# A change to a kernel

A Trainium2 kernel in raw Bass. Each change is traced through the code before it is run; then its result is given, and at the end why.

## The inputs

From the reference program:

~~~python
D_MODEL = 1024
BATCH = 1
SEQ = 128
DEPTH = 2
DEC_BATCH = 1
DEC_SEQ = 256
PAST_LEN = 128
GRID_W = 64
N_HEADS = 8
N_KV_HEADS = 4
HEAD_DIM = 64
KV_GROUP = N_HEADS // N_KV_HEADS
ROPE_THETA = 10000.0
Q_BLOCK = 128
ATTN_Q_W = N_HEADS * HEAD_DIM
ATTN_KV_W = N_KV_HEADS * HEAD_DIM
GMLP_GROUPS = 4
GMLP_CHUNK = 128
GMLP_GROUP_W = 128
GMLP_W = GMLP_GROUPS * GMLP_GROUP_W
DN_HEADS = 4
DN_DK = 128
DN_DV = 128
DN_W = DN_HEADS * DN_DV
DN_CHUNK = 64
CONV_K = 5
N_DIR = 2
N_BRANCH = 3
BRANCH_W = 512
IN_SIZES = (ATTN_Q_W, ATTN_KV_W, ATTN_KV_W, GMLP_W, GMLP_W, 3 * DN_W, N_DIR * DN_HEADS, N_DIR * DN_HEADS, DN_W, N_BRANCH * D_MODEL)
IN_W = sum(IN_SIZES)
FFN_DIM = 2816
N_EXPERTS = 8
TOP_K = 2
EXPERT_DIM = 1408
N_MOD = 6
EPS = 1e-6
kernel_name = 'hybrid_diffusion_prefix_trunk_step'
~~~

The reference program's inputs, by name, type and shape:

~~~text
x_prompt: float32 [1, 128, 1024]
x_sample: float32 [1, 256, 1024]
cache_attn_k: float32 [1, 2, 128, 4, 64]
cache_attn_v: float32 [1, 2, 128, 4, 64]
state_delta: float32 [1, 2, 2, 4, 128, 128]
c: float32 [1, 1024]
c_ctx: float32 [1024]
ada_w: float32 [2, 1024, 6144]
ada_b: float32 [2, 6144]
norms: float32 [2, 4, 1024]
w_in: float32 [2, 1024, 7184]
qk_norm: float32 [2, 2, 64]
gmlp_norm: float32 [2, 512]
gmlp_ws: float32 [2, 4, 128, 128]
gmlp_bs: float32 [2, 4, 128]
dn_conv: float32 [2, 5, 1536]
dn_a_log: float32 [2, 2, 4]
dn_dt_bias: float32 [2, 2, 4]
dn_norm: float32 [2, 128]
w_branch: float32 [2, 3, 512, 1024]
w_out: float32 [2, 1024, 1024]
ffn_w_gate: float32 [1, 1024, 2816]
ffn_w_up: float32 [1, 1024, 2816]
ffn_w_down: float32 [1, 2816, 1024]
moe_router: float32 [1, 1024, 8]
moe_w_gate: float32 [1, 8, 1024, 1408]
moe_w_up: float32 [1, 8, 1024, 1408]
moe_w_down: float32 [1, 8, 1408, 1024]
~~~

## The kernel

This version passes the check below. Parts that the changes do not touch are left out, as marked.

~~~python
import math
from contextlib import ExitStack
import numpy as np
import concourse.bass as bass
from concourse import mybir
F32 = mybir.dt.float32
F32R = mybir.dt.float32r
BF16 = mybir.dt.bfloat16
U32 = mybir.dt.uint32
I32 = mybir.dt.int32
ALU = mybir.AluOpType
ACT = mybir.ActivationFunctionType
AX = mybir.AxisListType
P = 128
D = 1024
KT = D // P
DEPTH = 2
CTX, LAT = 128, 256
TOK = CTX + LAT
NT = TOK // P
# ... lines 21 to 25 left out
FFN = 2816
NE, ED = 8, 1408
EPS = 1e-6
TOP_K, SLOTS = 2, P
NI = 1 + (TOP_K * TOK + (NE - 1) * (SLOTS - 1)) // SLOTS + 1
MIN_ITEMS = TOP_K * TOK // SLOTS
FG, FE = FFN // P, ED // P
C_QA, C_KA, C_U, C_V, C_DN, C_BA, C_Z, C_GATE = 0, 512, 1024, 1536, 2048, 3584, 3600, 4112
NSLOT = 4
SLOT = 4096
# ... lines 36 to 59 left out
def constants():
# ... lines 61 to 79 left out
    parts += [i <= j, np.tile(np.arange(P) + 1.0, (P, 1)), np.tile((e[None] < e[:, None]).reshape(1, -1), (P, 1)),
              np.tile(np.arange(NI), (P, 1))]
    return np.ascontiguousarray(np.concatenate([np.asarray(x, np.float32) for x in parts], 1))
NRES = 5 * P + 128 + 2 + 3 + NE
NMASK = 2 * len(LEVELS) * P
NROUTE = 2 * P + NE * NE + NI
NCST = NRES + NMASK + NROUTE
def build(nc, cst_d, x_prompt, x_sample, cache_k, cache_v, state_in, c, c_ctx, ada_w, ada_b, norms, w_in, qk_norm,
# ... lines 88 to 90 left out
    with ctx:
        def sb(name, n, dt=F32):
            return ctx.enter_context(nc.sbuf_tensor(name, [P, n], dt))
# ... lines 94 to 96 left out
        def sb_at(name, n):
            t = sb(name, n)
            place[name] = nc.sbuf_base - 4 * n
            return t
        def upper(name, where, first, n):
            return nc.alloc_sbuf_tensor_at(name, [P, n], F32R, offset=place[where] + 4 * first)
        ring = sb_at("ring", NSLOT * SLOT)
        H = sb_at("hT", KT * TOK)
# ... lines 105 to 111 stand in the diff
        rows = sb("rowsT", 64 + 96 + 24 + 120)
        modv = sb("modv", DEPTH * 96)
        sm = sb("small", 768)
        def v3(ap, a):
            return ap.rearrange("p (a b) -> p a b", a=a)
        hT, xT = v3(H[:, :], KT), v3(RX[:, 0:KT * TOK], KT)
        yT = v3(RX[:, 3072:6144], KT)
        sqT, sqP = v3(GT[:, 0:3072], KT), v3(CV[:, 0:3072], KT)
        gates = v3(GT[:, :], 24)
        pre = v3(GT[:, 0:12 * CROW], 12)
        dsq = v3(GT[:, 12 * CROW:12 * CROW + 8 * COUT], 8)
        cv = v3(CV[:, :], 12)
        vtok = CV[:, 8 * COUT:8 * COUT + 1536].rearrange("p (t h e) -> p t h e", t=NT, h=DNH)
        ktok = KK_[:, :].rearrange("p (t h e) -> p t h e", t=NT, h=DNH)
        oT = OT[:, :].rearrange("p (b k n) -> p b k n", b=3, k=4)
# ... lines 127 to 130 left out
        iota8 = cst[:, 773:773 + NE]
# ... lines 132 to 144 left out
        wsT = OT[:, 3072:3584]
        ggain = OT[:, 3584:4096]
        qkgain = OT[:, 4096:4224]
        asq = v3(OT[:, 0:2304], NT)
        kcache, vcache = GT[:, 8192:8448], GT[:, 8448:8704]
        wsraw = v3(GT[:, 8704:9216], 4)
        gsc = GT[:, 7168:7680]
        rt = [GT[:, 384 * i:384 * (i + 1)].rearrange("p (h a q) -> p h a q", h=12, a=2) for i in range(4)]
# ... lines 153 to 157 left out
        osum = v3(OT[:, 3072:4608], NT)
        zs = v3(CV[:, 0:1536], NT)
        merged = v3(CV[:, 1536:4608], KT)
        btmp = [RX[:, 6144 + 384 * i:6528 + 384 * i] for i in range(3)]
        sgb = v3(RX[:, 6144:6912], 2)
        ringS = upper("ring_split", "ring", 0, NSLOT * SLOT)
        hT_hi = v3(upper("hT_hi", "work", 7168, KT * TOK)[:, :], KT)
        hT_lo = v3(upper("hT_lo", "hT", 0, KT * TOK)[:, :], KT)
        hid_hi = v3(upper("hid_hi", "gates", 0, FG * TOK)[:, :], FG)
# ... lines 167 to 193 stand in the diff
        def small(n):
            off[0] += n
            assert off[0] <= 768
            return sm[:, off[0] - n:off[0]]
# ... lines 198 to 204 stand in the diff
        ass, amx, anm, ars = small(36), small(24), small(24), small(24)
        vss, oss = small(3), small(12)
        m8, i8, i8f = small(24), small(24), small(24)
        oh0, oh1, comb = (v3(small(24), NT) for _ in range(3))
        baw = OT[:, 4224:4352]
        dngain = sb("dngain", DK)
        rs = sb("rstd", TOK)
        rtw = sb("routerw", KT * NE)
        B = [ctx.enter_context(nc.psum_tensor(f"bank{i}", [P, 512], F32)) for i in range(8)]
        s_slot = [sem(f"slot{i}_full") for i in range(NSLOT)]
# ... lines 215 to 225 stand in the diff
            if PER[name] * layer + n > 0:
                eng.wait_ge(S[name], PER[name] * layer + n)
        def linker(eng, step):
            n = [0]
            def link(ins):
                n[0] += 1
                ins.then_inc(step, 1)
                eng.wait_ge(step, n[0])
# ... lines 234 to 245 left out
        M_GU, M_DN, M_SLOT = 6, 4, 5
# ... lines 247 to 261 left out
        def freed(eng, unit):
# ... lines 263 to 265 left out
            if kind == "ada":
                eng.wait_ge(ada_mm, at[0] + 1)
            elif kind == "w":
                layer, i = at
                if i < 14:
                    wait(eng, "proj_mm", layer, WIN_END[i])
                elif i < 18:
                    wait(eng, "br_mm", layer, 2 * (i - 13))
                else:
                    wait(eng, "wo_mm", layer, 4 * (i - 17))
            elif at[0] < FF_GU:
                eng.wait_ge(gu_u, 2 * (at[0] + 1))
            else:
                eng.wait_ge(down_mm, at[0] - FF_GU + 1)
        FF_LOOP = 4
        def ff_arrived(eng, j, it):
            u = at_ring("ff", j)
            eng.wait_ge(s_slot[slot(u)], full(u) + ((full(u + 2 * FF_LOOP) - full(u)) * it if it is not None else 0))
        def ff_parts(j):
            u = at_ring("ff", j)
            r0, h0 = slot(u) * SLOT, slot(u + 1) * SLOT
            n, parts = (KT * 256, 2) if j < FF_GU else (FG * P, 1)
            return [(ring[:, r0 + g * n:r0 + (g + 1) * n], ringS[:, h0 + g * n:h0 + (g + 1) * n],
# ... lines 289 to 299 stand in the diff
            return ots_full if j % M_SLOT == M_SLOT - 1 else s_slot[slot(U_MOE + j % M_SLOT)]
        def m_full(j, i):
            s = j % M_SLOT
            at_start = 0 if s == M_SLOT - 1 else full(U_MOE + s - NSLOT)
            here = m_dmas(s) + (m_dmas(s + M_SLOT) if j >= M_SLOT else 0)
            return 16 * (m_dmas(s) + m_dmas(s + M_SLOT)) * i + at_start + 16 * here
        block = ctx.enter_context(nc.Block())
        @block.sync
        def _(sp):
            def load(unit, dst, src):
                sp.dma_start(dst, src).then_inc(s_slot[slot(unit)], 16)
            sp.dma_start(cst[:, :], cst_d[:, 0:NRES]).then_inc(cst_in, 16)
            xtok = v3(RX[:, 3072:6144], NT)
            sp.dma_start(xtok[:, 0], x_prompt[0]).then_inc(x_in, 16)
            sp.dma_start(xtok[:, 1:3], x_sample[0].rearrange("(t p) n -> p t n", p=P)).then_inc(x_in, 16)
            for u, (kind, *at) in enumerate(order):
                if u == 1:
                    sp.wait_ge(rows_in, 96)
                if kind == "w" and at[1] == 4:
                    wait(sp, "xn", at[0], 1)
                    wait(sp, "sq", at[0], 1)
                    sp.dma_start(xpark.rearrange("p (k n) -> p k n", k=KT), xT).then_inc(parked, 16)
# ... lines 322 to 339 left out
                elif at[0] < FF_GU:
                    d = ring[:, slot(u) * SLOT:(slot(u) + 1) * SLOT].rearrange("p (g k n) -> p g k n", g=2, k=KT)
# ... lines 342 to 347 left out
            def moe_load(e, j):
                ex = slice(0, 1) if e is None else bass.ds(e, 1)
                if j < M_GU:
                    n = 256 if j < M_GU - 1 else P
                    d = m_place(j)[:, 0:16 * n].rearrange("p (g k n) -> p g k n", g=2, k=KT)
                    for g, w in enumerate((moe_g, moe_u)):
                        src = w[0, ex, :, 256 * j:256 * j + n].rearrange("a (k p) n -> p (a k) n", p=P)
                        sp.dma_start(d[:, g], src).then_inc(m_sem(j), 16)
                else:
                    n0 = 256 * (j - M_GU)
                    src = moe_d[0, ex, :, n0:n0 + 256].rearrange("a (k p) n -> p (a k) n", p=P)
                    sp.dma_start(m_place(j)[:, 0:FE * 256].rearrange("p (k n) -> p k n", k=FE), src).then_inc(m_sem(j), 16)
            for j in range(4):
                freed(sp, U_MOE + j)
                moe_load(None, j)
# ... lines 363 to 381 stand in the diff
                sp.wait_ge(xo_ev, 2 * t + 2)
                dst = y_prompt[0] if t == 0 else y_sample[0, (t - 1) * P:t * P, :]
                sp.dma_start(dst, v3(GT[:, 0:3072], NT)[:, t]).then_inc(y_out, 16)
            sp.wait_ge(y_out, 16 * NT)
        @block.gpsimd
        def _(pool):
# ... lines 388 to 399 left out
            for layer in range(DEPTH):
                wait(pool, "x_new", layer, 0)
                for dst, src in ((v3(baw, KT), w_in[layer, :, C_BA:C_BA + 16].rearrange("(k p) n -> p k n", p=P)),
# ... lines 403 to 407 left out
                    pool.dma_start(dst, src).then_inc(lw_in, 16)
# ... lines 409 to 458 left out
                        pool.wait_ge(st_out, 32 * (layer + 1))
                        for d in range(2):
                            pool.dma_start(state[:, d], state_in[0, layer, d].rearrange("h k e -> k h e")).then_inc(st_in, 16)
                wait(pool, "s_or", layer, 6)
                wait(pool, "s_st", layer, 12)
                wait(pool, "oc_mm", layer, 3)
# ... lines 465 to 470 stand in the diff
        @block.tensor
        def _(pe):
            mm = nc.tensor.matmul
            def tr(out, in_):
                return nc.tensor.transpose(out, in_, ident)
# ... lines 476 to 480 left out
            for i in range(4):
                tr(B[0][:, i * P:(i + 1) * P], st[:, i]).then_inc(rt_mm, 1)
            pe.wait_ge(x_in, 32)
            xtok = v3(RX[:, 3072:6144], NT)
            for t in range(NT):
                for half in range(2):
                    for k in range(4):
                        last = tr(B[2 + 2 * t + half][:, k * P:(k + 1) * P], xtok[:, t, (4 * half + k) * P:(4 * half + k + 1) * P])
# ... lines 489 to 532 left out
            for layer in range(DEPTH):
# ... lines 534 to 562 left out
                for j in range(8):
                    if j >= 2:
                        wait(pe, "droot", layer, j - 1)
                    mm(B[2 + j % 2][:, 0:COUT], ones, dsq[:, j], start=True, stop=True).then_inc(S["dst"], 1)
                token_tiles(layer, T_UV + 3, unit(6))
                wait(pe, "g_ok", layer, 1)
                for t in range(NT):
                    c0 = 32 * t
# ... lines 571 to 616 left out
                def scores(i):
# ... lines 618 to 623 left out
                    mm(B[2 + i % 2][:, 0:P if t == 0 else TOK], q, keys, start=True, stop=True).then_inc(S["at_s"], 1)
# ... lines 625 to 803 left out
                def gate_up(j, it=None):
                    first = 2 * j + (2 * FF_LOOP * it if it is not None else 0)
                    parts = [(v3(hi, KT), v3(lo, KT)) for _, hi, lo in ff_parts(j)]
                    for r in range(2):
                        for g, (done, used) in enumerate(((gu_g, gu_s), (gu_u, gu_h))):
# ... lines 809 to 812 left out
                            hi, lo = parts[g]
                            split_product(B[2 * g + r][:, 0:TOK], lambda k: hi[:, k, r * P:(r + 1) * P],
                                          lambda k: lo[:, k, r * P:(r + 1) * P], hT_hi, hT_lo, KT).then_inc(done, 1)
                if layer == 0:
# ... lines 817 to 824 left out
                    for m in range(8):
# ... lines 826 to 829 left out
                        (_, hi, lo), = ff_parts(j)
                        split_product(B[4 + m % 2][:, 0:TOK], lambda k: v3(hi, FG)[:, k], lambda k: v3(lo, FG)[:, k],
                                      hid_hi, hid_lo, FG).then_inc(down_mm, 1)
                else:
                    pe.wait_ge(ada_cp, 2 * ADA_U)
                    for t in range(NT):
                        for k in range(KT):
                            last = mm(B[6][:, NE * t:NE * (t + 1)], hT[:, k, t * P:(t + 1) * P], v3(rtw[:, :], KT)[:, k],
                                      start=k == 0, stop=k == KT - 1)
                    last.then_inc(rl_mm, 1)
                    for n in range(2 * NT):
                        t, half = divmod(n, 2)
                        for k in range(4):
                            last = tr(B[H_BANK[n]][:, k * P:(k + 1) * P], hT[:, 4 * half + k, t * P:(t + 1) * P])
                        last.then_inc(ht_mm, 1)
                    pe.wait_ge(rl_ok, 1)
                    pe.wait_ge(route_in, 16)
                    for t in range(NT + 1):
                        c0 = 32 + NE * t
                        for a in range(min(t + 1, NT)):
# ... lines 850 to 862 stand in the diff
                        for m in range(KT):
                            pe.wait_ge(sc_ad, KT * i + (m if m else 1))
# ... lines 865 to 903 stand in the diff
            wait(pe, "x_new", DEPTH, 0)
            for t in range(NT):
                for half in range(2):
                    for k in range(4):
                        last = tr(B[2 + 2 * t + half][:, k * P:(k + 1) * P], xT[:, 4 * half + k, t * P:(t + 1) * P])
                    last.then_inc(xo_mm, 1)
        @block.scalar
        def _(act):
            go = nc.scalar.activation
            link = linker(act, act_step)
            def copy(out, in_):
                return go(out, in_, ACT.Copy)
            act.wait_ge(rt_ev, 4)
            go(rows[:, 160:176], rows[:, 160:176], ACT.Silu).then_inc(sc_ok, 1)
            for t in range(NT):
                for half in range(2):
                    act.wait_ge(xt_mm, 2 * t + half + 1)
                    copy(xT[:, 4 * half:4 * half + 4, t * P:(t + 1) * P], v3(B[2 + 2 * t + half][:, :], 4)).then_inc(xt_ev, 1)
            def square(src, dst):
                go(dst, src, ACT.Square).then_inc(S["sq"], 1)
# ... lines 924 to 934 left out
            def ada_copy(n, b, buf):
                act.wait_ge(ada_mm, n + 1)
                copy(ada_rows(n, buf), B[b + n % 2][0:2, :]).then_inc(ada_ev, 1)
            act.wait_ge(xt_ev, 2 * NT)
            for layer in range(DEPTH):
# ... lines 940 to 956 left out
                for j in range(12):
                    wait(act, "proj_mm", layer, j + 1)
                    copy(pre[:, j, 2:2 + CTX], B[j % 2][:, 0:CTX])
                    copy(pre[:, j, CTX + 6:CTX + 6 + LAT], B[j % 2][:, CTX:TOK]).then_inc(S["proj_ev"], 1)
# ... lines 961 to 963 left out
                for t in range(NT):
                    wait(act, "proj_mm", layer, T_A + t + 1)
                    for a in range(2):
                        src = B[(T_A + t) % 2][:, 256 * a:256 * a + 256].rearrange("p (b c d) -> p b c d", b=2, c=2)
                        dst = qkv[:, t, 256 * a:256 * a + 256].rearrange("p (c b d) -> p b c d", b=2, c=2)
# ... lines 969 to 983 left out
                wait(act, "conv", layer, 12)
# ... lines 985 to 988 left out
                go(GT[:, 12 * CROW:12 * CROW + 8 * COUT], CV[:, 0:8 * COUT], ACT.Square).then_inc(S["dsq"], 1)
                for j in range(8):
                    wait(act, "dst", layer, j + 1)
# ... lines 992 to 1007 left out
                for i in range(6):
                    wait(act, "kvt_mm", layer, i + 1)
                    dst = vtok[:, i] if i < 3 else ktok[:, i - 3]
                    copy(dst, v3(B[(5, 6, 7, 2, 3, 4)[i]][:, :], 4)).then_inc(S["kvt_ev"], 1)
                for i in range(6):
                    wait(act, "tr_mm", layer, i + 1)
                    if i < 3:
                        copy(qTt[:, :, i * P:(i + 1) * P], v3(B[2 + i][:, :], 4)).then_inc(S["tr_ev"], 1)
                    elif i < 5:
                        copy(kTt[:, :, 256 * (i - 3):256 * (i - 2)], v3(B[2 + i][:, :], 2)).then_inc(S["tr_ev"], 1)
                    else:
                        copy(wsT, B[7][:, :]).then_inc(S["tr_ev"], 1)
                for t in range(NT):
                    wait(act, "b_t", layer, t + 1)
                    copy(oT[:, 1, :, t * P:(t + 1) * P], v3(B[5 + t][:, :], 4)).then_inc(S["b_ev"], 1)
                n_at = NT * HEADS
                for i in range(n_at + 3):
# ... lines 1025 to 1033 left out
                    if 1 <= i <= n_at:
# ... lines 1035 to 1039 left out
                        copy(PTb[:, j % 2, 0:w], B[4 + j % 2][:, 0:w]).then_inc(S["at_pt"], 1)
                    if i >= 10 and i % 8 == 2:
                        t = i // 8 - 1
                        wait(act, "at_pv", layer, 8 * (t + 1))
                        copy(oT[:, 0, :, t * P:(t + 1) * P], v3(B[6 + t % 2][:, :], 4)).then_inc(S["at_o"], 1)
# ... lines 1045 to 1050 left out
                for pair in range(3):
# ... lines 1052 to 1058 left out
                    for s in range(1, len(LEVELS)):
                        gate()
                        for d in range(2):
                            wait(act, "d_w", layer, 10 * pair + 2 * (s - 1) + d + 1)
                            copy(dn(d, B_W), v3(B[2 + 3 * d][:, :], 4)).then_inc(S["d_we"], 1)
                    for d in range(2):
                        wait(act, "d_uw", layer, 2 * pair + d + 1)
                        copy(dn(d, B_VU), v3(B[2 + 3 * d][:, :], 4))
                        copy(dn(d, B_KW), v3(B[3 + 3 * d][:, :], 4)).then_inc(S["d_uwe"], 1)
# ... lines 1068 to 1072 left out
                go(RX[:, 6144:7680], OT[:, 3072:4608], ACT.Square).then_inc(S["oc_sq"], 1)
# ... lines 1074 to 1076 left out
                go(GT[:, :], GT[:, :], ACT.Sigmoid).then_inc(S["gsig"], 1)
                wait(act, "oc_mm", layer, 3)
                for t in range(NT):
                    copy(oT[:, 2, :, t * P:(t + 1) * P], v3(B[2 + t][:, :], 4)).then_inc(S["oc_ev"], 1)
                ada_copy(at["oc"][0], 6, KK_)
                for m in range(8):
                    wait(act, "wo_mm", layer, m + 1)
                    copy(yT[:, m], B[m % 2][:, 0:TOK]).then_inc(S["wo_ev"], 1)
# ... lines 1085 to 1100 left out
                if layer == 0:
                    def upper_parts(j, it=None):
# ... lines 1103 to 1105 left out
                        for raw, hi, _ in ff_parts(j):
                            copy(hi, raw).then_inc(w_hi, 1)
# ... lines 1108 to 1112 left out
                    copy(hT_hi[:, 0:4], hT[:, 0:4]).then_inc(hs_a, 1)
                    upper_parts(0)
                    unit(0)
                    with act.Fori(0, 2) as it:
                        for j in range(1, 1 + FF_LOOP):
                            unit(j, it)
                    for j in range(1 + 2 * FF_LOOP, FF_GU):
                        unit(j)
                    for m in range(1, 8):
# ... lines 1122 to 1151 stand in the diff
                for n in at["n4"]:
                    ada_copy(n, 6, ada_buf)
            for t in range(NT):
                for half in range(2):
                    act.wait_ge(xo_mm, 2 * t + half + 1)
                    copy(v3(GT[:, 0:3072], NT)[:, t, 512 * half:512 * (half + 1)], B[2 + 2 * t + half][:, :]).then_inc(xo_ev, 1)
        @block.vector
        def _(dve):
# ... lines 1160 to 1169 left out
            for i, (lo, n) in enumerate(((0, 64), (64, 96), (160, 24), (184, 120))):
                dve.wait_ge(rt_mm, 4)
                v.tensor_copy(rows[:, lo:lo + n], B[0][:, i * P:i * P + n]).then_inc(rt_ev, 1)
# ... lines 1173 to 1176 left out
            def ada_take(n, b):
                layer, i = divmod(n, ADA_U)
                dve.wait_ge(ada_t, n + 1)
                dst = mod[:, layer].rearrange("p a k s -> p (a k) s")[:, 4 * i:4 * i + 4]
                v.tensor_tensor(dst, v3(B[b + n % 2][:, 0:8], 4), bc(adab[:, layer, 4 * i:4 * i + 4], 2), ALU.add).then_inc(ada_cp, 1)
# ... lines 1182 to 1210 left out
            for layer in range(DEPTH):
# ... lines 1212 to 1219 left out
                for j in range(12):
# ... lines 1221 to 1227 left out
                    ins.then_inc(S["conv"], 1)
# ... lines 1229 to 1302 left out
                for pair in range(3):
# ... lines 1304 to 1331 left out
                    for step in range(2):
                        for d in range(2):
# ... lines 1334 to 1337 left out
                            v.tensor_tensor(dn(d, B_VN)[r], dn(d, B_VU)[r], v3(B[2 + 3 * d][r, :], 4), ALU.subtract).then_inc(S["s_vn"], 1)
# ... lines 1339 to 1382 left out
                def hidden(idx, r):
                    dve.wait_ge(gu_s, idx + 1)
                    dve.wait_ge(gu_u, idx + 1)
                    hi, lo = (x[:, bass.ds(idx, 1)].rearrange("p a n -> p (a n)") for x in (hid_hi, hid_lo))
                    v.tensor_tensor(hidf[:, r], B[2 + r][:, 0:TOK], sgb[:, r], ALU.mult).then_inc(gu_f, 1)
                    dve.wait_ge(gu_f, idx + 1)
                    v.tensor_copy(hi, hidf[:, r]).then_inc(gu_hi, 1)
                    dve.wait_ge(gu_hi, idx + 1)
                    v.tensor_tensor(lo, hidf[:, r], hi.bitcast(F32), ALU.subtract).then_inc(gu_h, 1)
                def lower_parts(j, it=None):
                    for g, (raw, hi, lo) in enumerate(ff_parts(j)):
                        dve.wait_ge(w_hi, ff_part(j, it, g))
                        v.tensor_tensor(lo, raw, hi.bitcast(F32), ALU.subtract).then_inc(w_lo, 1)
# ... lines 1396 to 1399 left out
                if layer == 0:
                    wait(dve, "h_v", layer, 8)
                    link(v.tensor_copy(hT_hi[:, 4:8], hT[:, 4:8]))
                    v.tensor_tensor(hT_lo[:, 4:8], hT[:, 4:8], hT_hi[:, 4:8].bitcast(F32), ALU.subtract).then_inc(hs_ok, 1)
                    dve.wait_ge(hs_a, 1)
                    v.tensor_tensor(hT_lo[:, 0:4], hT[:, 0:4], hT_hi[:, 0:4].bitcast(F32), ALU.subtract).then_inc(hs_ok, 1)
# ... lines 1406 to 1418 left out
                else:
# ... lines 1420 to 1428 left out
                    v.tensor_tensor(m8[:, 1::8], m8[:, 1::8], m8[:, 0::8], ALU.subtract).then_inc(rl_c, 1)
# ... lines 1430 to 1434 left out
                    for t in range(NT):
                        for j, (oh, pk) in enumerate(((oh0, sel), (oh1, picked))):
                            c0 = 8 * t + j
                            v.tensor_scalar(oh[:, t], iota8, i8f[:, c0:c0 + 1], m8[:, c0:c0 + 1], ALU.is_equal, ALU.mult)
                            last = v.tensor_scalar(pk[:, t], iota8, i8f[:, c0:c0 + 1], None, ALU.is_equal)
# ... lines 1440 to 1442 left out
                    for half in range(2):
                        v.memset(ytok[:, 512 * half:512 * (half + 1)], 0.0).then_inc(yt_ok, 1)
                    v.memset(scatT, 0.0).then_inc(wt_ev, 1)
                    dve.wait_ge(rk_mm, 1)
                    v.tensor_tensor(rank, v3(B[6][:, 32:56], NT), sel, ALU.mult)
                    link(v.tensor_copy(cnt, B[6][:, 56:64]))
                    link(v.tensor_scalar(nit, cnt, 0.0, None, ALU.is_gt))
                    for n in range(1, NT):
                        link(v.scalar_tensor_tensor(nit, cnt, float(SLOTS * n), nit, ALU.is_gt, ALU.add))
                    link(v.tensor_scalar(nit[:, 0:1], nit[:, 0:1], 1.0, None, ALU.max))
                    link(v.tensor_tensor(tri8, before, nit.unsqueeze(1).to_broadcast([P, NE, NE]), ALU.mult))
                    link(v.tensor_reduce(e_lo, tri8, AX.X, ALU.add))
                    link(v.tensor_tensor(e_hi, e_lo, nit, ALU.add))
                    lo, hi = (x.unsqueeze(1).to_broadcast([P, NI, NE]) for x in (e_lo, e_hi))
                    v.tensor_tensor(own, lo, bc(item, NE), ALU.is_le)
                    link(v.tensor_tensor(own2, hi, bc(item, NE), ALU.is_gt))
                    link(v.tensor_tensor(own, own, own2, ALU.mult))
# ... lines 1460 to 1466 stand in the diff
                    link(v.tensor_scalar(it_lo, it_lo, float(SLOTS), None, ALU.mult))
                    own4 = own.unsqueeze(2).to_broadcast([P, NI, NT, NE])
                    link(v.tensor_tensor(oprod, own4, rank.unsqueeze(1).to_broadcast([P, NI, NT, NE]), ALU.mult))
                    link(v.tensor_reduce(it_rank, oprod, AX.X, ALU.add))
                    v.tensor_tensor(it_rank, it_rank, bc(it_lo, NT), ALU.subtract)
                    link(v.tensor_tensor(oprod, own4, comb.unsqueeze(1).to_broadcast([P, NI, NT, NE]), ALU.mult))
                    link(v.tensor_reduce(it_comb, oprod, AX.X, ALU.add))
                    def of_item(x, i):
                        ap = x[:, bass.ds(i, 1)].rearrange("p a t -> p (a t)")
                        return ap.unsqueeze(2).to_broadcast([P, NT, SLOTS])
                    def choose(i):
                        v.tensor_tensor(esel, slot1.unsqueeze(1).to_broadcast([P, NT, SLOTS]), of_item(it_rank, i),
                                        ALU.is_equal).then_inc(sel_ok, 1)
                    def add_up(i):
                        dve.wait_ge(sc_ad, KT * i + 1)
# ... lines 1482 to 1502 stand in the diff
                for n in at["n4"]:
                    ada_take(n, 6)
_INS = ["x_prompt", "x_sample", "cache_attn_k", "cache_attn_v", "state_delta", "c", "c_ctx", "ada_w", "ada_b", "norms", "w_in",
        "qk_norm", "gmlp_norm", "gmlp_ws", "gmlp_bs", "dn_conv", "dn_a_log", "dn_dt_bias", "dn_norm", "w_branch", "w_out",
        "ffn_w_gate", "ffn_w_up", "ffn_w_down", "moe_router", "moe_w_gate", "moe_w_up", "moe_w_down"]
_OUTS = [(1, CTX, D), (1, LAT, D), (1, DEPTH, CTX, KVH, HD), (1, DEPTH, CTX, KVH, HD), (1, DEPTH, 2, DNH, DK, DK)]
def kernel(**inputs):
# ... lines 1510 to 1523 left out
    return tuple(r.results[0][f"out_{i}"] for i in range(len(_OUTS)))
~~~

## The check

Each version is built for the chip and then run in the instruction-level simulator with its race detector on. The run must end, and the outputs must be finite and agree with the reference within bounds. A version can fail by a data race, a semaphore race, a deadlock, NaN or inf, wrong values, a read of memory that it has not written, or a refusal by the build. The simulator fills memory that was never written with NaN and refuses most reads of bytes that still belong to an earlier tile. The race detector takes semaphore waits and drains, with what follows from them, as order. Queue order serves between TensorE's matmuls and transposes, except in the row-tile case below; on another engine it does not order a compute instruction's write after an earlier compute instruction's read, whatever the distance. It also counts as data races, when nothing orders them, two engines on one PSUM bank and 32-partition quadrant, reads included; two matmuls from different row tiles of one tiling mode into one bank and quadrant; and two Pool instructions in which different Q7 cores both read or both write the same 16 partitions, the cores being counted from each operand's start partition. A wait on an engine's compute instruction covers its earlier compute instructions. Most reads of SBUF or PSUM bytes last written under another tensor's name are refused, padding included.

## Change 1, to the kernel above

~~~diff
--- before.py
+++ after.py
@@ -105,7 +105,7 @@
         GT = sb_at("gates", 24 * TOK)
         CV = sb_at("conv", 12 * COUT)
         KK_ = sb("ktok", NT * 512)
-        OT = sb("oT", 12 * TOK)
+        OT = sb_at("oT", 12 * TOK)
         RX = sb_at("work", 10240)
         cst = sb("cst", NRES)
         lmask = sb("lmask", 2 * len(LEVELS) * P, BF16)
@@ -167,27 +167,39 @@
         hid_lo = v3(upper("hid_lo", "conv", 0, FG * TOK)[:, :], FG)
         hidf = v3(GT[:, FG * TOK:FG * TOK + 2 * TOK], 2)
         ada_buf = RX[:, 6144:7168]
-        m_off = [0]
+        m_off = [0, 0]
         def gt(n):
             m_off[0] += n
             assert m_off[0] <= 9216
             return GT[:, m_off[0] - n:m_off[0]]
-        ehid, xg = v3(gt(FE * SLOTS), FE), v3(gt(KT * SLOTS), KT)
+        def gt_split(name, n):
+            m_off[0] += n
+            assert m_off[0] <= 9216
+            return upper(name, "gates", m_off[0] - n, n)[:, :]
+        def kk(n):
+            m_off[1] += n
+            assert m_off[1] <= NT * 512
+            return KK_[:, m_off[1] - n:m_off[1]]
+        xg_hi, xg_lo = (v3(gt_split(f"xg_{p}", KT * SLOTS), KT) for p in ("hi", "lo"))
+        ehid_hi, ehid_lo = (v3(gt_split(f"ehid_{p}", FE * SLOTS), FE) for p in ("hi", "lo"))
+        ehid = v3(gt(2 * 256), 2)
         ytok, scatT = gt(D), gt(TOK)
         esel, wsel = v3(gt(NT * SLOTS), NT), v3(gt(NT * SLOTS), NT)
-        esg = v3(gt(4 * P), 2)
+        esg = v3(gt(2 * 256), 2)
         route = gt(NROUTE)
+        it_rank, it_comb = v3(gt(NI * NT), NI), v3(gt(NI * NT), NI)
         tri, slot1 = route[:, 0:P], route[:, P:2 * P]
         before, item = v3(route[:, 2 * P:2 * P + NE * NE], NE), route[:, 2 * P + NE * NE:NROUTE]
-        sel2 = gt(NT * NE).rearrange("p (t e) -> p t e", t=NT), gt(NT * NE).rearrange("p (t e) -> p t e", t=NT)
-        rank = v3(gt(NT * NE), NT)
-        cnt, nit, e_lo, e_hi = (gt(NE) for _ in range(4))
-        tri8 = v3(gt(NE * NE), NE)
-        own, own2 = v3(gt(NI * NE), NI), v3(gt(NI * NE), NI)
-        it_e, it_lo = gt(NI), gt(NI)
-        oprod = gt(NI * NT * NE).rearrange("p (i t e) -> p i t e", i=NI, t=NT)
-        it_rank, it_comb = v3(gt(NI * NT), NI), v3(gt(NI * NT), NI)
-        h2tok = v3(CV[:, 0:3072], NT)
+        sel2 = tuple(kk(NT * NE).rearrange("p (t e) -> p t e", t=NT) for _ in range(2))
+        rank = v3(kk(NT * NE), NT)
+        cnt, nit, e_lo, e_hi = (kk(NE) for _ in range(4))
+        tri8 = v3(kk(NE * NE), NE)
+        own, own2 = v3(kk(NI * NE), NI), v3(kk(NI * NE), NI)
+        it_e, it_lo = kk(NI), kk(NI)
+        oprod = kk(NI * NT * NE).rearrange("p (i t e) -> p i t e", i=NI, t=NT)
+        w_upper = upper("w_upper_a", "work", 6144, SLOT), upper("w_upper_b", "conv", 0, SLOT)
+        otS = upper("oT_split", "oT", 0, SLOT)
+        h2tok = v3(H[:, :], NT)
         def ada_rows(n, buf):
             return buf[0:2, 512 * (n % 2):512 * (n % 2 + 1)]
         off = [0]
@@ -198,7 +210,7 @@
         ba = v3(small(48), NT)
         beta, gg, t1, t2, beg, edec, eg = (v3(small(24), NT) for _ in range(7))
         gcs = v3(small(24), NT)
-        table = small(NI + 1).bitcast(I32)
+        table = small(NI + 2).bitcast(I32)
         gm = small(48).rearrange("p (t c n) -> p t c n", t=NT, c=2)
         egl = small(48).rearrange("p (t c n) -> p t c n", t=NT, c=2)
         expa, dtb = small(8), small(8)
@@ -215,11 +227,11 @@
         S = {n: sem(n) for n in PER}
         (cst_in, mask_in, rows_in, x_in, bf_ok, rt_mm, rt_ev, sc_ok, xt_mm, xt_ev, ada_mm, ada_ev, ada_t, ada_cp, mod_ok, lw_in, cache_in, dn_in, parked,
          unparked, kv_out, st_out, st_in, y_out, gu_g, gu_u, gu_s, gu_f, gu_hi, gu_h, hs_a, hs_ok, w_hi, w_lo, down_mm, down_ev, rl_mm, rl_c, rl_e, rl_ok, rk_mm, tbl_ok, ht_mm, ht_ev, route_in,
-         ots_full, mg_mm, msg_ok, mh_ok, wsel_ok, sel_ok, ga_mm, ga_ev, wt_mm, wt_ev, dn_mm, yt_ok, sc_mm, sc_ad,
+         ots_full, mw_hi, mv_lo, mp_lo, th_mm, hh_ok, hl_ok, ga_lo, mg_mm, msg_ok, mh_ok, wsel_ok, sel_ok, ga_mm, ga_ev, wt_mm, wt_ev, dn_mm, yt_ok, sc_mm, sc_ad,
          xo_mm, xo_ev, sp_turn, act_step, dve_step, pool_step) = (sem(n) for n in (
             "cst_in mask_in rows_in x_in bf_ok rt_mm rt_ev sc_ok xt_mm xt_ev ada_mm ada_ev ada_t ada_cp mod_ok lw_in cache_in dn_in parked "
             "unparked kv_out st_out st_in y_out gu_g gu_u gu_s gu_f gu_hi gu_h hs_a hs_ok w_hi w_lo down_mm down_ev rl_mm rl_c rl_e rl_ok rk_mm tbl_ok ht_mm ht_ev route_in "
-            "ots_full mg_mm msg_ok mh_ok wsel_ok sel_ok ga_mm ga_ev wt_mm wt_ev dn_mm yt_ok sc_mm sc_ad "
+            "ots_full mw_hi mv_lo mp_lo th_mm hh_ok hl_ok ga_lo mg_mm msg_ok mh_ok wsel_ok sel_ok ga_mm ga_ev wt_mm wt_ev dn_mm yt_ok sc_mm sc_ad "
             "xo_mm xo_ev sp_turn act_step dve_step pool_step").split())
         H_BANK = (0, 1, 3, 4, 5, 7)
         def wait(eng, name, layer, n):
@@ -289,11 +301,43 @@
                      ringS[:, r0 + g * n:r0 + (g + 1) * n]) for g in range(parts)]
         def ff_part(j, it, g):
             return 2 * FF_LOOP * it + 2 * j + g + 1 if it is not None else 2 * min(j, FF_GU) + max(j - FF_GU, 0) + g + 1
-        def m_place(j):
+        def m_place(j, split=False):
             if j % M_SLOT == M_SLOT - 1:
-                return OT[:, 0:SLOT]
+                return (otS if split else OT)[:, 0:SLOT]
             k = slot(U_MOE + j % M_SLOT)
-            return ring[:, k * SLOT:(k + 1) * SLOT]
+            return (ringS if split else ring)[:, k * SLOT:(k + 1) * SLOT]
+        M_HALF = 2
+        G_IT, D_IT = M_HALF * M_GU, M_HALF * M_DN
+        def m_shape(j):
+            return (2, KT, 256 if j < M_GU - 1 else P) if j < M_GU else (1, FE, 256)
+        def m_tiles(j, h):
+            k = m_shape(j)[1]
+            return range(0, (k + 1) // 2) if h == 0 else range((k + 1) // 2, k)
+        def m_view(ap, j):
+            g, k, n = m_shape(j)
+            return ap[:, 0:g * k * n].rearrange("p (g k n) -> p g k n", g=g, k=k)
+        def m_half(ap, j, h):
+            ks = m_tiles(j, h)
+            return m_view(ap, j)[:, :, ks.start:ks.stop].rearrange("p g k n -> p g (k n)")
+        def m_used(eng, j, h, i):
+            if j < M_GU:
+                eng.wait_ge(mg_mm, G_IT * i + M_HALF * j + h + 1)
+            else:
+                eng.wait_ge(dn_mm, D_IT * i + M_HALF * (j - M_GU) + h + 1)
+        def m_upper(act, j, h, i):
+            if h == 0:
+                act.wait_ge(m_sem(j), m_full(j, i))
+            nc.scalar.activation(m_half(w_upper[j % 2], j, h), m_half(m_place(j), j, h), ACT.Copy).then_inc(mw_hi, 1)
+        def m_lower(eng, op, j, h, i, done):
+            eng.wait_ge(mw_hi, M_HALF * (M_GU + M_DN) * i + M_HALF * j + h + 1)
+            op.tensor_tensor(m_half(m_place(j, True), j, h), m_half(m_place(j), j, h), m_half(w_upper[j % 2], j, h).bitcast(F32),
+                             ALU.subtract).then_inc(done, 1)
+        V_IT, POOL_U = M_HALF * 8, (M_GU, M_GU + 1)
+        def m_split(pe, j, h, i):
+            if j in POOL_U:
+                pe.wait_ge(mp_lo, M_HALF * (len(POOL_U) * i + (j - M_GU)) + h + 1)
+            else:
+                pe.wait_ge(mv_lo, V_IT * i + M_HALF * (j if j < M_GU else j - len(POOL_U)) + h + 1)
         def m_dmas(j):
             return 2 if j < M_GU else 1
         def m_sem(j):
@@ -363,19 +407,17 @@
             wait(sp, "br_mm", 1, 8)
             moe_load(None, 4)
             for j in range(M_SLOT, M_GU + M_DN):
-                sp.wait_ge(mg_mm, j - M_SLOT + 1)
+                m_used(sp, j - M_SLOT, 1, 0)
                 moe_load(None, j)
             sp.wait_ge(tbl_ok, 1)
             n_items = sp.value_load(table[0:1, NI:NI + 1], min_val=MIN_ITEMS, max_val=NI - 1)
             with sp.Fori(1, n_items) as i:
                 e = sp.value_load(table[0:1, bass.ds(i, 1)], min_val=0, max_val=NE - 1)
                 for j in range(M_GU + M_DN):
-                    if j == 0:
-                        sp.wait_ge(mg_mm, M_GU * i)
-                    elif j < M_SLOT:
-                        sp.wait_ge(dn_mm, M_DN * i + (j - M_DN))
+                    if j < M_SLOT:
+                        m_used(sp, j + M_SLOT, 1, i - 1)
                     else:
-                        sp.wait_ge(mg_mm, M_GU * i + (j - M_SLOT + 1))
+                        m_used(sp, j - M_SLOT, 1, i)
                     sp.sem_inc(sp_turn, 1)
                     moe_load(e, j)
             for t in range(NT):
@@ -465,6 +507,12 @@
                 pool.dma_start(xT, xpark.rearrange("p (k n) -> p k n", k=KT)).then_inc(unparked, 16)
             wait(pool, "br_ev", 1, 8)
             pool.dma_start(route, cst_d[:, NRES + NMASK:NCST]).then_inc(route_in, 16)
+            pool.wait_ge(tbl_ok, 1)
+            n_items = pool.value_load(table[0:1, NI:NI + 1], min_val=MIN_ITEMS, max_val=NI - 1)
+            with pool.Fori(0, n_items) as i:
+                for j in POOL_U:
+                    for h in range(M_HALF):
+                        m_lower(pool, nc.gpsimd, j, h, i, mp_lo)
             pool.wait_ge(unparked, 16 * DEPTH)
             pool.wait_ge(kv_out, 32 * DEPTH)
             pool.wait_ge(st_out, 32 * DEPTH)
@@ -850,13 +898,12 @@
                             last = mm(B[6][:, c0:c0 + NE], tri if a == t else ones, sel2[0][:, a], start=a == 0,
                                       stop=a == min(t, NT - 1))
                     last.then_inc(rk_mm, 1)
-                    def gather():
-                        for m in range(KT):
+                    def gather(half):
+                        for m in range(4 * half, 4 * half + 4):
                             for t in range(NT):
-                                last = mm(B[4 + m // 4][:, (m % 4) * P:(m % 4 + 1) * P], h2tok[:, t, m * P:(m + 1) * P], esel[:, t],
+                                last = mm(B[4 + half][:, (m % 4) * P:(m % 4 + 1) * P], h2tok[:, t, m * P:(m + 1) * P], esel[:, t],
                                           start=t == 0, stop=t == NT - 1)
-                            if m % 4 == 3:
-                                last.then_inc(ga_mm, 1)
+                        last.then_inc(ga_mm, 1)
                     def scatter(i):
                         pe.wait_ge(yt_ok, 2 * i + 2)
                         pe.wait_ge(wt_ev, i + 1)
@@ -865,39 +912,52 @@
                             mm(B[6 + m % 2][:, 0:TOK], ytok[:, m * P:(m + 1) * P], scatT, start=True, stop=True).then_inc(sc_mm, 1)
                     pe.wait_ge(ht_ev, 2 * NT)
                     pe.wait_ge(sel_ok, 1)
-                    gather()
+                    gather(0)
+                    gather(1)
+                    def product(out, j, h, x_hi, x_lo):
+                        hi, lo = m_view(w_upper[j % 2], j), m_view(m_place(j, True), j)
+                        n_k = m_shape(j)[1]
+                        for k in m_tiles(j, h):
+                            mm(out, x_hi[:, k], hi[:, :, k], start=k == 0, stop=False)
+                            mm(out, x_hi[:, k], lo[:, :, k], start=False, stop=False)
+                            last = mm(out, x_lo[:, k], hi[:, :, k], start=False, stop=k == n_k - 1)
+                        return last
+                    def turn_hidden(j, i):
+                        pe.wait_ge(mh_ok, M_GU * i + j + 1)
+                        if j >= 2:
+                            pe.wait_ge(hl_ok, M_GU * i + j - 1)
+                        for m in range(m_shape(j)[2] // P):
+                            last = tr(B[2 + j % 2][:, m * P:(m + 1) * P], ehid[:, j % 2, m * P:(m + 1) * P])
+                        last.then_inc(th_mm, 1)
                     n_items = pe.value_load(table[0:1, NI:NI + 1], min_val=MIN_ITEMS, max_val=NI - 1)
                     with pe.Fori(0, n_items) as i:
-                        pe.wait_ge(ga_ev, 2 * i + 2)
+                        pe.wait_ge(ga_lo, 2 * i + 2)
                         for j in range(M_GU):
-                            n = 256 if j < M_GU - 1 else P
-                            pe.wait_ge(m_sem(j), m_full(j, i))
                             if j >= 2:
                                 pe.wait_ge(mh_ok, M_GU * i + j - 1)
-                            w = m_place(j)[:, 0:16 * n].rearrange("p (g k n) -> p g k n", g=2, k=KT)
-                            for g in range(2):
-                                for m in range(n // P):
-                                    for k in range(KT):
-                                        c0 = g * n + m * P
-                                        last = mm(B[j % 2][:, c0:c0 + SLOTS], w[:, g, k, m * P:(m + 1) * P], xg[:, k],
-                                                  start=k == 0, stop=k == KT - 1)
-                            last.then_inc(mg_mm, 1)
+                            out = B[j % 2][:, 0:2 * m_shape(j)[2]].rearrange("p (g n) -> p g n", g=2)
+                            for h in range(M_HALF):
+                                m_split(pe, j, h, i)
+                                product(out, j, h, xg_hi, xg_lo).then_inc(mg_mm, 1)
                             if j == 0:
                                 scatter(i)
+                            else:
+                                turn_hidden(j - 1, i)
                         pe.wait_ge(sel_ok, i + 2)
                         pe.wait_ge(sc_ad, KT * i + KT)
                         for t in range(NT):
                             last = tr(B[6][:, t * P:(t + 1) * P], wsel[:, t])
                         last.then_inc(wt_mm, 1)
-                        gather()
-                        pe.wait_ge(mh_ok, M_GU * i + M_GU)
-                        for j in range(M_DN):
-                            pe.wait_ge(m_sem(M_GU + j), m_full(M_GU + j, i))
-                            w = m_place(M_GU + j)[:, 0:FE * 256].rearrange("p (k n) -> p k n", k=FE)
-                            for k in range(FE):
-                                last = mm(B[2 + j // 2][:, 256 * (j % 2):256 * (j % 2 + 1)], ehid[:, k], w[:, k], start=k == 0,
-                                          stop=k == FE - 1)
-                            last.then_inc(dn_mm, 1)
+                        gather(0)
+                        turn_hidden(M_GU - 1, i)
+                        gather(1)
+                        pe.wait_ge(hl_ok, M_GU * i + M_GU)
+                        for j in range(M_GU, M_GU + M_DN):
+                            c0 = 256 * (j - M_GU)
+                            out = B[2 + c0 // 512][:, c0 % 512:c0 % 512 + 256].rearrange("p (g n) -> p g n", g=1)
+                            for h in range(M_HALF):
+                                m_split(pe, j, h, i)
+                                product(out, j, h, ehid_hi, ehid_lo).then_inc(dn_mm, 1)
                     scatter(n_items)
                 sum_squares(layer, 4, sqP)
                 ada_units(at["n4"], 6, ada_buf)
@@ -1122,30 +1182,55 @@
                         upper_parts(FF_GU + m)
                     act.wait_ge(down_ev, 8)
                 else:
+                    act.wait_ge(ht_mm, 2 * NT)
                     for n in range(2 * NT):
-                        act.wait_ge(ht_mm, n + 1)
                         copy(h2tok[:, n // 2, 512 * (n % 2):512 * (n % 2 + 1)], B[H_BANK[n]][:, :]).then_inc(ht_ev, 1)
                     act.wait_ge(rl_c, 1)
                     go(m8[:, 1::8], m8[:, 1::8], ACT.Exp).then_inc(rl_e, 1)
                     def gathered(i):
                         for half in range(2):
                             act.wait_ge(ga_mm, 2 * i + half + 1)
-                            copy(xg[:, 4 * half:4 * half + 4], v3(B[4 + half][:, :], 4)).then_inc(ga_ev, 1)
-                    gathered(0)
-                    n_items = act.value_load(table[0:1, NI:NI + 1], min_val=MIN_ITEMS, max_val=NI - 1)
-                    with act.Fori(0, n_items) as i:
+                            copy(xg_hi[:, 4 * half:4 * half + 4], v3(B[4 + half][:, :], 4)).then_inc(ga_ev, 1)
+                    def hidden_upper(j, i):
+                        act.wait_ge(th_mm, M_GU * i + j + 1)
+                        n = m_shape(j)[2] // P
+                        copy(ehid_hi[:, 2 * j:2 * j + n], v3(B[2 + j % 2][:, 0:n * P], n)).then_inc(hh_ok, 1)
+                    def ahead(j, h, i):
+                        j2, i2 = (j + 2, i) if j + 2 < M_GU + M_DN else (j + 2 - M_GU - M_DN, i + 1)
+                        m_used(act, j, h if m_shape(j) == m_shape(j2) else 1, i)
+                        m_upper(act, j2, h, i2)
+                    def item_upper(i, last):
                         for j in range(M_GU):
-                            n = 256 if j < M_GU - 1 else P
-                            act.wait_ge(mg_mm, M_GU * i + j + 1)
+                            ahead(j, 0, i)
+                            n = m_shape(j)[2]
+                            act.wait_ge(mg_mm, G_IT * i + M_HALF * (j + 1))
                             if j >= 2:
                                 act.wait_ge(mh_ok, M_GU * i + j - 1)
                             go(esg[:, j % 2, 0:n], B[j % 2][:, 0:n], ACT.Silu).then_inc(msg_ok, 1)
+                            ahead(j, 1, i)
+                            if j:
+                                hidden_upper(j - 1, i)
                         act.wait_ge(wt_mm, i + 1)
                         copy(scatT, B[6][:, 0:TOK]).then_inc(wt_ev, 1)
+                        hidden_upper(M_GU - 1, i)
                         gathered(i + 1)
-                        for half in range(2):
-                            act.wait_ge(dn_mm, M_DN * i + 2 * half + 2)
-                            copy(ytok[:, 512 * half:512 * (half + 1)], B[2 + half][:, :]).then_inc(yt_ok, 1)
+                        for j in range(M_GU, M_GU + M_DN):
+                            if j < M_GU + 2 or not last:
+                                for h in range(M_HALF):
+                                    ahead(j, h, i)
+                            if j % 2:
+                                half = (j - M_GU) // 2
+                                act.wait_ge(dn_mm, D_IT * i + M_HALF * 2 * (half + 1))
+                                copy(ytok[:, 512 * half:512 * (half + 1)], B[2 + half][:, :]).then_inc(yt_ok, 1)
+                    for j in range(2):
+                        for h in range(M_HALF):
+                            m_upper(act, j, h, 0)
+                    gathered(0)
+                    n_items = act.value_load(table[0:1, NI:NI + 1], min_val=MIN_ITEMS, max_val=NI - 1)
+                    last_item = act.value_load(table[0:1, NI + 1:NI + 2], min_val=MIN_ITEMS - 1, max_val=NI - 2)
+                    with act.Fori(0, last_item) as i:
+                        item_upper(i, False)
+                    item_upper(last_item, True)
                     act.wait_ge(sc_ad, KT * n_items + KT + 1)
                 square(yT, sqP)
                 root(layer, 4)
@@ -1460,7 +1545,8 @@
                     link(v.tensor_tensor(own2, own, iota8.unsqueeze(1).to_broadcast([P, NI, NE]), ALU.mult))
                     link(v.tensor_reduce(it_e, own2, AX.X, ALU.add))
                     v.tensor_copy(table[:, 0:NI], it_e)
-                    v.tensor_copy(table[:, NI:NI + 1], e_hi[:, NE - 1:NE]).then_inc(tbl_ok, 1)
+                    v.tensor_copy(table[:, NI:NI + 1], e_hi[:, NE - 1:NE])
+                    v.tensor_scalar(table[:, NI + 1:NI + 2], e_hi[:, NE - 1:NE], 1.0, None, ALU.subtract).then_inc(tbl_ok, 1)
                     link(v.tensor_tensor(own2, own, lo, ALU.mult))
                     link(v.tensor_reduce(it_lo, own2, AX.X, ALU.add))
                     link(v.tensor_tensor(it_lo, item, it_lo, ALU.subtract))
@@ -1482,21 +1568,53 @@
                         for m in range(KT):
                             dve.wait_ge(sc_mm, KT * i + m + 1)
                             v.tensor_tensor(yT[:, m], B[6 + m % 2][:, 0:TOK], yT[:, m], ALU.add).then_inc(sc_ad, 1)
-                    choose(0)
-                    n_items = dve.value_load(table[0:1, NI:NI + 1], min_val=MIN_ITEMS, max_val=NI - 1)
-                    with dve.Fori(0, n_items) as i:
+                    def lower(j, i):
+                        for h in range(M_HALF):
+                            m_lower(dve, v, j, h, i, mv_lo)
+                    def gathered(i):
+                        for half in range(2):
+                            dve.wait_ge(ga_ev, 2 * i + half + 1)
+                            ks = slice(4 * half, 4 * half + 4)
+                            v.tensor_tensor(xg_lo[:, ks], v3(B[4 + half][:, :], 4), xg_hi[:, ks].bitcast(F32),
+                                            ALU.subtract).then_inc(ga_lo, 1)
+                    def hidden_lower(j, i):
+                        dve.wait_ge(hh_ok, M_GU * i + j + 1)
+                        n = m_shape(j)[2] // P
+                        ks = slice(2 * j, 2 * j + n)
+                        v.tensor_tensor(ehid_lo[:, ks], v3(B[2 + j % 2][:, 0:n * P], n), ehid_hi[:, ks].bitcast(F32),
+                                        ALU.subtract).then_inc(hl_ok, 1)
+                    def item_lower(i, last):
                         dve.wait_ge(sel_ok, i + 1)
                         dve.wait_ge(ga_mm, 2 * i + 2)
                         v.tensor_tensor(wsel, esel, of_item(it_comb, i), ALU.mult).then_inc(wsel_ok, 1)
                         dve.wait_ge(wsel_ok, i + 1)
                         choose(i + 1)
                         for j in range(M_GU):
-                            n = 256 if j < M_GU - 1 else P
+                            if j + 2 < M_GU:
+                                lower(j + 2, i)
+                            n = m_shape(j)[2]
                             dve.wait_ge(msg_ok, M_GU * i + j + 1)
-                            dst = GT[:, 2 * j * SLOTS:2 * j * SLOTS + n]
-                            v.tensor_tensor(dst, B[j % 2][:, n:2 * n], esg[:, j % 2, 0:n], ALU.mult).then_inc(mh_ok, 1)
+                            v.tensor_tensor(ehid[:, j % 2, 0:n], B[j % 2][:, n:2 * n], esg[:, j % 2, 0:n], ALU.mult).then_inc(mh_ok, 1)
                             if j == 0:
                                 add_up(i)
+                            else:
+                                hidden_lower(j - 1, i)
+                        hidden_lower(M_GU - 1, i)
+                        gathered(i + 1)
+                        for j in (M_GU + 2, M_GU + 3):
+                            lower(j, i)
+                        if not last:
+                            for j in range(2):
+                                lower(j, i + 1)
+                    choose(0)
+                    lower(0, 0)
+                    gathered(0)
+                    lower(1, 0)
+                    n_items = dve.value_load(table[0:1, NI:NI + 1], min_val=MIN_ITEMS, max_val=NI - 1)
+                    last_item = dve.value_load(table[0:1, NI + 1:NI + 2], min_val=MIN_ITEMS - 1, max_val=NI - 2)
+                    with dve.Fori(0, last_item) as i:
+                        item_lower(i, False)
+                    item_lower(last_item, True)
                     add_up(n_items)
                     dve.wait_ge(sc_ad, KT * n_items + KT + 1)
                 add_branch(layer, 4, 5, 2)
~~~

### Trace

1. Hunks in order.
 - OT becomes `sb_at`.
 - The MoE carve: GT gets `xg_hi/lo`, `ehid_hi/lo`, `ehid` 2x256; routing scratch moves to KK_; `w_upper_a` on RX 6144:10240, `w_upper_b` on CV 0:4096, `oT_split` on OT; `h2tok` moves from CV to H.
 - `table` grows by one word. Eight semaphores are added.
 - Helpers appear for halves, upper and lower parts.
 - SP waits go through `m_used`. Pool gains a loop over j=6,7.
 - PE: halved gather, split products, transposes of the hidden block. ACT: rounded uppers, two weights ahead. DVE: `table[NI+1]`, lower parts, last item peeled.

2. Sizes. NI = 1+1657//128+1 = 14, NROUTE = 256+64+14 = 334. GT: 1024+1024+1408+1408 = 4864; ehid 5376; ytok 6400; scatT 6784; esel and wsel 7552; esg 8064; route 8398; two times 42 gives 8482, under 9216. KK_: 48+24+32+64+224+28+336 = 756, under 1536. `small` totals 635, under 768. `w_upper_a` ends at 10240, exactly the width of RX. All fit, with little SBUF growth.

3. Are the reused bytes free? `h2tok` overwrites hT, which PE reads for router logits and six groups of four transposes. ACT now does `act.wait_ge(ht_mm, 2 * NT)` before the first copy, so all those reads are complete. Gathers read H under the same name. The KK_ ada rows are finished, since PE waits `ada_cp, 2 * ADA_U` before `rl_mm`, and DVE routing follows that. `w_upper_a` lies over btmp, ada_buf and layer 0's hT_hi; ACT writes it after `rl_c` (DVE) and `ht_mm` (PE). CV's merged is read by PE before `ht_mm`. Route at GT 8064 sits in gate row 21; the `br_ev` 8 wait was already there for rows 13 and 14, and 8 likely means all rows read; the gate-reading lines are left out.

4. Names. Raw weights arrive as ring/oT; the lower part goes in place under ring_split/oT_split. Is raw read after that? Upper h reads only half h, lower h reads and writes only half h, and `m_half` keeps both g while selecting k 0:4 or 4:8 (0:6 and 6:11 for down). PE reads the split name. The next DMA rewrites the raw name over exactly the columns read: 4096, 2048 for j=5, 2816 for down. No cross-name read.

5. Counters. `mw_hi`: 20 per item; ACT issues j0h0, j0h1, j1h0, j1h1 first, then j+2 in order, ending each nonlast item with next 0 and 1. Value for i=0, j=2, h=0 is 5: correct. `mv_lo`: 16 per item, order 0..5, 8, 9; j=8 gives 2*6+1 = 13: correct. `mp_lo`: 4 per item, j=7,h=1 gives 4. `mg_mm` 12, `dn_mm` 8, `th_mm`, `hh_ok`, `hl_ok` 6, `ga_lo` 2. All have one producer and agree.

6. Overwriting w_upper[j%2]. `ahead(j, h, i)` waits for PE's half h when shapes match, otherwise half 1. Pairs 0-2, 1-3, 2-4, 6-8, 7-9 match; 3-5, 4-6, 5-7, 8-0, 9-1 differ and wait for the end. The lower reads precede PE through `m_split`. Closed.

7. SP. First item: load 5 waits mg_mm 2, load 9 waits mg_mm 10. Item i: load 0 waits 12i (`m_used` of j=5, i-1), load 1 waits dn_mm 8(i-1)+2, load 5 waits mg_mm 12i+2. ACT alone waits `m_full`; that wait precedes the next increment through mw_hi, lower, PE, SP. No semaphore race.

8. Does the cycle run? Start: ACT uppers 0 and 1 need only DMA; DVE lower(0), `gathered(0)` needs ACT's ga_ev, then lower(1). Item 0: PE product 0 after mv_lo 1 and 2; ACT upper 2h0 after mg_mm 1, silu after 2, upper 2h1; DVE lower(2), multiply, add_up while PE scatters. PE product 1, then transpose 0 after mh_ok 1. ACT `hidden_upper(0)` follows upper 3h1, whose need is mg_mm 4, already signalled before the transpose. DVE lower(3), multiply 1, hidden_lower(0). Middle j=3: PE needs mh_ok 2 and lower(3); available. Load 5 for ACT's ahead(3) needs product 0 only. Tail: PE weights transpose, gather(0), turn 5, gather(1); ACT scatT, hidden_upper(5), gathered; DVE hidden_lower(5), gathered, lower 8 and 9. Down 6 needs Pool, fed by ahead(4). Last item: ahead runs for j=6,7 only, and lower stops at 9. No cycle.

9. PSUM. B[j%2]: ACT silu, then DVE after msg_ok, then PE j+2 after mh_ok. B[2],B[3]: the first transpose of an item follows scatter's yt_ok wait; later ones wait `hl_ok`, and hidden_lower follows hh_ok, so ACT and DVE do not share a bank at once. Down waits hl_ok 6i+6. B[4],B[5]: DVE after ga_ev; PE waits ga_lo 2i+2. Do two groups in B[2] spoil each other by the bank-wide clearing of bits that the Trainium skill's PSUM page describes? The 0:256 group is finished before 256:512 starts, and only bits are cleared. Fine.

10. Data reuse. ehid[0] at j=2 is written after hidden_lower(0), hence after transpose 0. esg[0] of the next item follows mg_mm, behind PE's mh_ok 6i+6. xg_hi/lo rewrite follows ga_mm, after all gate products. ehid_hi rewrite follows the next th_mm, after down. ytok rewrite comes after that item's scatter.

11. Math. Output is slots by 2n: silu of 0:n times n:2n, transposed to hidden by slots; hi·hi + hi·lo + lo·hi, start only at k=0, stop at the final k. Width 512 is one bank. Sound.

12. Operands. Pool touches SBUF only, which the GPSIMD page requires, and its per-core partitions match. DVE has one PSUM input. Table: the NI+1 write carries tbl_ok; ACT loads it after ga_mm, Pool after tbl_ok, DVE after its later link waits. Index last+1 is at most 13. Whether the builder objects to Pool writing F32R is not shown.

13. Forecast. No fault follows from the printed lines. The riskiest access is the in-place lower part with two-ahead w_upper; `m_used(act, j, h if m_shape(j) == m_shape(j2) else 1, i)` closes it. Passing is expected, with residual risk in hidden lines and register use.

Verdict before the run: it passes the check (chance of passing: 80 in 100).

### Result

The version passed the check.

## Why change 1 passed

A near version failed with a data race:

~~~text
RaceCondition: Single-core race (core 0)
WRITE(w_upper_b_59) without proper synchronization with prior op READ(w_upper_b_59) which is PE instruction #5144, but this WRITE is only synchronized with PE instructions through #5141.
Prior Instruction I-6503 :  PE Matmult out=[dt.float32@bank1_set:[[512, 128], [1, 512]]] in=[dt.float32r@w_upper_b_59_set+1024:[[4096, 128], [2048, 2], [1, 256]], dt.float32r@xg_lo_55_set+512:[[1024, 128], [1, 128]]] start_tensor_calc=False stop_tensor_calc=False tile_size=(128, 128) tile_position=(0, 0) 
[cut]
~~~

From that version to this one (the hunks that bear on the fault; 4 others are left out):

~~~diff
--- before.py
+++ after.py
@@ -1197,6 +1197,6 @@
                         copy(ehid_hi[:, 2 * j:2 * j + n], v3(B[2 + j % 2][:, 0:n * P], n)).then_inc(hh_ok, 1)
                     def ahead(j, h, i):
-                        m_used(act, j, h, i)
                         j2, i2 = (j + 2, i) if j + 2 < M_GU + M_DN else (j + 2 - M_GU - M_DN, i + 1)
+                        m_used(act, j, h if m_shape(j) == m_shape(j2) else 1, i)
                         m_upper(act, j2, h, i2)
                     def item_upper(i, last):
~~~

The easiest place to break is the reuse of `w_upper[j % 2]` two weights ahead. `m_half` cuts a weight by its k tiles, so half 0 and half 1 are disjoint only between weights of the same shape. Weight 3 has shape (2, 8, 256): its half 1 occupies columns 1024:2048 and 3072:4096. Weight 5 has shape (2, 8, 128): its half 0 occupies 0:512 and 1024:1536. Writing half 0 of weight 5 therefore overwrites columns that half 1 of weight 3 still needs.

`m_used(act, j, h if m_shape(j) == m_shape(j2) else 1, i)` makes ACT wait for the whole old weight when the shapes differ. The near version had `m_used(act, j, h, i)`. Its message prints a read of `w_upper_b` at +1024 with steps 2048 and 1, 2 by 256 elements, into bank 1 with `xg_lo` at +512. That is k=4 of a full gate/up weight, the third matmul of that tile: PE #5144. The WRITE was ordered only through #5141, the end of half 0. Likely the pair is weight 3 against weight 5, because the 1-to-3 reuse has equal shapes. The rule comes from the message and the check: a compute instruction's write needs a wait or an explicit drain, or what follows from them, that covers another engine's earlier read of the same bytes.

The trace in hindsight. The forecast was right, and step 6 decided it, naming the mismatched pairs 3-5, 4-6, 5-7, 8-0 and 9-1. Three statements are false. Step 1: "Eight semaphores are added"; the diff adds seven (`mw_hi mv_lo mp_lo th_mm hh_ok hl_ok ga_lo`). Step 8: "ahead runs for j=6,7 only"; in the last item it runs for j=0 to 7, and only rounds 8 and 9 are skipped. Step 9: "later ones wait `hl_ok`"; the transpose for j=1 does not, and is covered by scatter's `yt_ok` wait. Step 3 rested on left-out lines for the gate rows and `merged`. The pass settles, for this check, those reuses, Pool writing F32R and register use; it settles nothing about the chip.

To carry over. When a buffer is refilled by halves as its old contents are consumed by halves, compute the column ranges of both shapes; where the shapes differ, check that the refill waits for every old half it overlaps.
